# A change to a kernel

A Trainium2 kernel in raw Bass. Each change is traced through the code before it is run; then its result is given, and at the end why.

## The inputs

From the reference program:

~~~python
D_MODEL = 2048
BATCH = 1
SEQ = 256
DEPTH = 1
MEM_LEN = 256
GRID_W = 64
N_MIXERS = 4
GROUP_W = D_MODEL // N_MIXERS
ML_HEADS = 4
ML_DH = GROUP_W // ML_HEADS
ML_CHUNK = 64
ML_CONV = 3
HG_HEADS = 4
HG_DK = GROUP_W // HG_HEADS
HG_CHUNK = 16
FN_GROUPS = 4
FN_CH = GROUP_W // FN_GROUPS
NA_HEADS = 8
NA_DH = GROUP_W // NA_HEADS
NA_KH = 8
NA_KW = 16
XA_HEADS = 4
XA_DH = D_MODEL // XA_HEADS
MOE_GROUPS = 4
MOE_PER_GROUP = 8
MOE_EXPERTS = MOE_GROUPS * MOE_PER_GROUP
MOE_TOPK = 2
MOE_FF = D_MODEL // 4
MOE_BLOCK = 128
EPS = 1e-6
F32 = jnp.float32
IN_SIZES = (GROUP_W, GROUP_W, GROUP_W, GROUP_W, 4 * ML_HEADS,
            GROUP_W, GROUP_W, GROUP_W, GROUP_W, GROUP_W,
            GROUP_W,
            GROUP_W, GROUP_W, GROUP_W)
IN_W = 13 * GROUP_W + 4 * ML_HEADS
kernel_name = 'hybrid_parallel_heads_hmoe_encoder'
_drawn_inputs = setup_inputs
def setup_inputs(seed: int = 0) -> dict:
    key = jax.random.key(seed)
    ks = jax.random.split(key, 24)
    nrm = lambda k, shape, scale: jax.random.normal(k, shape, F32) * scale
    gain = lambda k, shape: 1.0 + 0.02 * jax.random.normal(k, shape, F32)
    gate_base = jnp.tile(jnp.concatenate([jnp.zeros((ML_HEADS,), F32), jnp.linspace(3.0, 6.0, ML_HEADS, dtype=F32)]), 2)
    dsc = D_MODEL ** -0.5
    return {
        'x': nrm(ks[0], (BATCH, SEQ, D_MODEL), 1.0),
        'mem': nrm(ks[1], (BATCH, MEM_LEN, D_MODEL), 1.0),
        'norm_mix': gain(ks[2], (DEPTH, D_MODEL)),
        'norm_cross': gain(ks[3], (DEPTH, D_MODEL)),
        'norm_ffn': gain(ks[4], (DEPTH, D_MODEL)),
        'norm_final': gain(ks[5], (D_MODEL,)),
        'norm_mem': gain(ks[6], (D_MODEL,)),
        'w_in': nrm(ks[7], (DEPTH, D_MODEL, IN_W), dsc),
        'mlstm_conv': nrm(ks[8], (DEPTH, ML_CONV, 2 * GROUP_W), ML_CONV ** -0.5),
        'mlstm_gate_bias': gate_base[None, :] + nrm(ks[9], (DEPTH, 4 * ML_HEADS), 0.1),
        'hgrn_lower_bound': nrm(ks[10], (DEPTH, GROUP_W), 0.1),
        'na_rpb': nrm(ks[11], (DEPTH, NA_HEADS, 2 * NA_KH - 1, 2 * NA_KW - 1), 0.05),
        'group_gain': gain(ks[12], (DEPTH, D_MODEL)),
        'w_out': nrm(ks[13], (DEPTH, D_MODEL, D_MODEL), dsc),
        'xa_wq': nrm(ks[14], (DEPTH, D_MODEL, D_MODEL), dsc),
        'xa_wk': nrm(ks[15], (DEPTH, D_MODEL, D_MODEL), dsc),
        'xa_wv': nrm(ks[16], (DEPTH, D_MODEL, D_MODEL), dsc),
        'xa_wo': nrm(ks[17], (DEPTH, D_MODEL, D_MODEL), dsc),
        'moe_router_group': nrm(ks[18], (DEPTH, D_MODEL, MOE_GROUPS), dsc),
        'moe_router_expert': nrm(ks[19], (DEPTH, D_MODEL, MOE_EXPERTS), dsc),
        'moe_w1': nrm(ks[20], (DEPTH, MOE_EXPERTS, D_MODEL, MOE_FF), dsc),
        'moe_w3': nrm(ks[21], (DEPTH, MOE_EXPERTS, D_MODEL, MOE_FF), dsc),
        'moe_w2': nrm(ks[22], (DEPTH, MOE_EXPERTS, MOE_FF, D_MODEL), MOE_FF ** -0.5),
    }
def setup_inputs(seed=0):
    import zlib
    import numpy as np
    out = dict(_drawn_inputs(seed))
    spreads = {}
    factors = {'norm_cross': 8.0, 'norm_final': 7.543, 'norm_mem': 8.0, 'na_rpb': 2.695, 'norm_ffn': 8.0}
    for name, (base, spread) in spreads.items():
        noise = np.random.default_rng([zlib.crc32(name.encode()), seed]).standard_normal(out[name].shape)
        drawn = base * np.exp(spread * noise) if base else spread * noise
        out[name] = jnp.asarray(drawn.astype(out[name].dtype))
    for name, factor in factors.items():
        out[name] = (out[name] * factor).astype(out[name].dtype)
    return out
~~~

## The kernel

This version passes the check below. Parts that the changes do not touch are left out, as marked.

~~~python
from contextlib import ExitStack
import numpy as np
import concourse.bass as bass
from concourse import mybir
ALU = mybir.AluOpType
ACT = mybir.ActivationFunctionType
AX = mybir.AxisListType
F32 = mybir.dt.float32
I32 = mybir.dt.int32
U32 = mybir.dt.uint32
U8 = mybir.dt.uint8
F32R = mybir.dt.float32r
P = 128
D = 2048
KT = D // P
T = 256
NT = T // P
GW = 512
NH = 4
CH = 4
NCH = KT // CH
RING_A = 4
FF = 512
NE = 32
NG = 4
PG = NE // NG
ECH = 4
UNIT = 2
# ... lines 29 to 36 stand in the diff
WARM = 16
WARM_ROUTE = 12
GRID_W = 64
# ... lines 40 to 48 left out
W_IN = [
# ... lines 50 to 57 left out
HG_LEVELS = 8
# ... lines 59 to 81 left out
        same = (c[:, None] // (2 * h)) == (c[None, :] // (2 * h))
# ... lines 83 to 85 left out
    before = (c[:, None] < c[None, :]) * 1.0
# ... lines 87 to 91 left out
def position_table(rpb):
# ... lines 93 to 96 left out
    rows_ = T // GRID_W
# ... lines 98 to 157 left out
def bc_last(v, n):
    return v.unsqueeze(2).to_broadcast([v.shape[0], v.shape[1], n])
def program(nc, ins, out, dbg=None):
    dbg = dbg or {}
    with ExitStack() as ctx:
        def sb(name, shape, dt=F32):
            return ctx.enter_context(nc.sbuf_tensor(name, shape, dt))
# ... lines 165 to 168 left out
        extra = Arena(sb("extra", [P, 16 * 256]))
        def at_r(name, kib, shape):
            return nc.alloc_sbuf_tensor_at(name, shape, F32R, offset=base + int(kib * 1024))
        front = sb("front", [P, 104 + 4 + KT + 16 + P])
# ... lines 173 to 178 stand in the diff
        ps = ctx.enter_context(nc.psum_tensor("ps", [P, 8, 512], F32))
        h = arena(0, NT, D)
        ring_a = [arena(16 + 8 * i, CH, 512) for i in range(RING_A)]
        w_lo = [at_r(f"w_lo{i}", 16 + 8 * i, [P, CH, 512]) for i in range(RING_A)]
        w_hi = [[at_r(f"w_hi{n}{i}", kib + 4 * i, [P, CH // 2, 512]) for i in range(4)] for n, kib in enumerate((0, 168))]
        both = {G_IN: (at_r("x_both", 48, [P, 2, KT * T]), 0, 1), "mem": (at_r("m_both", 96, [P, 2, 2 * KT * T]), 0, 0),
                G_WQ: (at_r("q_both", 10, [P, 2, 104 * 256]), 38 * 256, 1)}
# ... lines 186 to 199 left out
        x0 = arena(112, NT, D)
# ... lines 201 to 213 left out
        hmask_f = arena(180.25, 2 * (HG_LEVELS - 1) * P)
# ... lines 215 to 219 left out
        wg = arena(196.25, KT, 32)
# ... lines 221 to 245 left out
        qT = arena(80, KT, T)
        xp = [arena(128 + 2 * i, NT, T) for i in range(XA_H)]
# ... lines 248 to 253 stand in the diff
        sel = arena(103.5, NT, EB)
        xe = [arena(48, KT, EB), arena(50, KT, EB)]
        sg, hT = arena(201.5, ECH, EB), arena(201, ECH, EB)
# ... lines 257 to 260 left out
        before, ones = routec[:, 0:P], routec[:, P:2 * P]
        iota, iota1, stack = [routec[:, 2 * P + k * EB:2 * P + (k + 1) * EB] for k in range(3)]
        iotap, row1 = routec[:, 2 * P + 3 * EB:2 * P + 3 * EB + 1], routec[:, 2 * P + 3 * EB + 1:]
        r_at = [0]
        def small(*shape):
            a = r_at[0]
            r_at[0] += int(np.prod(shape))
            assert r_at[0] <= 1024
            vv = rt[:, a:r_at[0]]
            return vv.rearrange("p (a b) -> p a b", b=shape[1]) if len(shape) == 2 else vv
# ... lines 271 to 278 left out
        rank1, weight = small(NE, NT), small(NE, NT)
        count, blocks, blk_in, blk_at, rtmp = [small(NE) for _ in range(5)]
        egrp, gsum, ggate, vdif, w0, w1, negm, over_rank = [small(NT) for _ in range(8)]
# ... lines 282 to 287 stand in the diff
        loads = [0] * len(slot_kib)
        landed = []
        def whole(at):
            first = at % len(slot_kib)
            return at % 2 == 0 and 2 * len(slot_kib) <= at < len(order) - 6 and slot_kib[first + 1] == slot_kib[first] + 16
        for at in range(len(order)):
# ... lines 294 to 300 left out
        def slot_of(n, m, i):
            first = i - i % UNIT
# ... lines 303 to 309 left out
        def bank(b, *shape):
# ... lines 311 to 314 left out
            if len(shape) == 3:
# ... lines 316 to 326 stand in the diff
                  "na_s", "na_m", "na_max", "na_p", "na_r", "na_t", "na_tev", "na_o", "na_y", "y_done",
                  "xs_pe", "xs_max", "xs_p", "xs_diag", "xs_t", "xs_tev", "xs_o", "xs_oa", "xs_od",
# ... lines 329 to 339 stand in the diff
            return g * NCH + i, w_hi[0 if g < G_WO else 1]
        def dense_chunk(g, i):
            if g < G_IN:
                w, c0 = ins["w_in"][0], W_IN[g][2]
# ... lines 344 to 352 left out
        def expert_rows(e, m, i, many):
            if m < 2:
                return of_expert((g1, g3)[m], e).rearrange("(p k) n -> p k n", k=KT)[:, ECH * i:ECH * (i + many), :]
            rows_ = of_expert(g2, e).rearrange("(p c) d -> p c d", c=ECH)
            return rows_[:, i:i + many, :] if many > 1 else rows_[:, i, :]
        @block.sync
        def _(sp):
# ... lines 360 to 366 left out
            sp.dma_start(front[:], ins["front"]).then_inc(S["front_in"], 16)
            first = dense_chunk(0, 0)
            sp.dma_start(x_t[:, 0:2, :], ins["x_t"][:, 0:2, :]).then_inc(S["xt_in0"], 16)
            sp.dma_start(ring_a[0][:, 0:2, :], first[:, 0:2, :]).then_inc(S["w_first"], 16)
            sp.dma_start(x_t[:, 2:CH, :], ins["x_t"][:, 2:CH, :]).then_inc(S["xt_in1"], 16)
            sp.dma_start(ring_a[0][:, 2:CH, :], first[:, 2:CH, :]).then_inc(s_ring[0], 16)
            sp.dma_start(x_t[:, CH:2 * CH, :], ins["x_t"][:, CH:2 * CH, :]).then_inc(S["xt_in2"], 16)
            load_dense(0, (1,))
# ... lines 375 to 381 stand in the diff
            sp.wait_ge(S["gate_pe"], 1)
            sp.wait_ge(S["x_lo"], KT // 2)
            sp.dma_start(mem_t, ins["mem_t"]).then_inc(S["mem_t_in"], 16)
            load_dense(3)
            sp.dma_start(mixc, ins["c_mix"]).then_inc(S["cmix_in"], 16)
            sp.dma_start(hmask_f, ins["c_masks"]).then_inc(S["cmask_in"], 16)
# ... lines 388 to 394 stand in the diff
            used = ("up_used0", "up_used1", "dn_used")
            def load_unit(at):
                n, m, i = order[at]
                parts, many = (2, 1) if at in IN_PARTS else (1, UNIT)
                for k in range(parts):
                    if at == len(slot_kib) and k == 0:
                        sp.wait_ge(S["r_pe"], 1)
                    elif at >= len(slot_kib):
                        was_n, was_m, was_i = order[at - len(slot_kib)]
                        sp.wait_ge(S[used[was_m]], was_n * ECH + was_i + (k + 1 if parts == 2 else UNIT))
# ... lines 405 to 408 left out
            def load_over(e, n):
                sp.wait_ge(S["dn_used"], n * ECH)
# ... lines 411 to 445 left out
            for at in range(len(slot_kib), len(order)):
                if order[at] == (3, 0, 0):
                    sp.wait_ge(S["dn_used"], ECH + 1)
                    sp.dma_start(fgain, ins["norm_final"].rearrange("(a d) -> a d", a=1).to_broadcast([P, D])).then_inc(S["fgain_in"], 16)
                if at == len(order) - 1:
                    was_n, was_m, was_i = order[at - len(slot_kib)]
                    sp.wait_ge(S[used[was_m]], was_n * ECH + was_i + UNIT)
                    sp.dma_start(piece(NE - 1, 2, 2), expert_rows(NE - 1, 2, 2, 1)).then_inc(S["dn_last"], 16)
                    sp.dma_start(piece(NE - 1, 2, 3), expert_rows(NE - 1, 2, 3, 1)).then_inc(s_slot[at % len(slot_kib)], 16)
                elif whole(at):
                    was_n, was_m, was_i = order[at + 1 - len(slot_kib)]
                    sp.wait_ge(S[used[was_m]], was_n * ECH + was_i + UNIT)
                    n, m, _ = order[at]
                    sp.dma_start(piece(n, m, 0, ECH), expert_rows(n, m, 0, ECH)).then_inc(s_slot[at % len(slot_kib)], 16)
                elif not (at % 2 and whole(at - 1)):
                    load_unit(at)
            def store(k):
                for j in range(NT):
                    sp.wait_ge(S["fin_dve"], k * NT + (j + 1))
                    sp.wait_ge(S["fin_act"], k * NT + (j + 1))
                    sp.dma_start(out[0, j * P:(j + 1) * P, :], hg[:, j, :]).then_inc(S["out_done"], 16)
# ... lines 467 to 482 stand in the diff
            for s in range(2 * HG_LEVELS):
# ... lines 484 to 491 left out
            def gained(n):
                for q in (0, 2):
                    j = DONE[q][1]
                    pool.wait_ge(S["c_add"], n * 4 + (q + 1))
                    nc.gpsimd.tensor_tensor(hg[:, j, 0:1024], h[:, j, 0:1024], fgain[:, 0:1024], ALU.mult).then_inc(S["f_gain"], 1)
# ... lines 497 to 509 stand in the diff
                    if kk >= 2:
# ... lines 511 to 571 left out
            def dense_split(g, feature_major, act, part=range(NCH)):
                b0 = 2 * pair(g)
                a_hi, a_lo = act
                for i in part:
# ... lines 576 to 578 left out
                    for c in range(CH):
# ... lines 580 to 592 left out
                        else:
                            for j in range(NT):
                                o_, rows_ = ps[:, b0 + j, :], slice(j * P, (j + 1) * P)
# ... lines 596 to 599 left out
            def row_of_scales(n):
# ... lines 601 to 603 left out
                last.then_inc(S["rms_pe"], 1)
            pe.wait_ge(S["pool_step"], 1)
# ... lines 606 to 612 stand in the diff
            last.then_inc(S["gate_pe"], 1)
# ... lines 614 to 622 left out
            def ml_ready():
                pe.wait_ge(S["cmix_in"], 16)
# ... lines 625 to 846 left out
            def last_stream(j, i):
                g, (a_hi, a_lo) = G_XO + 3, split[G_XO]
                n_split, hi_ring = split_chunk(g, i)
                o_, rows_ = ps[:, 2 * pair(g) + j, :], slice(j * P, (j + 1) * P)
# ... lines 851 to 907 left out
            pe.wait_ge(S["r_dve"], 1)
# ... lines 909 to 914 left out
            def gather(n):
                pe.wait_ge(S["sel_dve"], n + 1)
                if isinstance(n, int) and n == 0:
                    pe.wait_ge(S["hn_act"], NT)
# ... lines 919 to 925 stand in the diff
                last.then_inc(S["g_pe"], 1)
            def rank_rows(n):
                if not isinstance(n, int):
# ... lines 929 to 931 left out
                else:
                    pe.wait_ge(S["pick_all"], n)
# ... lines 934 to 936 left out
                last.then_inc(S["row_pe"], 1)
# ... lines 938 to 953 left out
            def sums(n):
                if not (isinstance(n, int) and n == 0):
                    pe.wait_ge(S["e_h"], n)
                for m in range(2):
                    pe.wait_ge(S["ev_g" if m == 0 else "ev_u"], n + 1)
                    for c in range(ECH):
                        for own in HALVES:
                            last = mm(bank(2 + m, ECH, EB)[own, c, :], up_ev[:, m, c * P + own.start:c * P + own.stop], stack,
                                      start=True, stop=True)
                    last.then_inc(S["sum_g" if m == 0 else "sum_u"], 1)
            def down(n, i):
# ... lines 965 to 972 stand in the diff
                    pe.wait_ge(*arrived(n, 2, i))
                for b in range(4):
                    last = mm(ps[EB * b:EB * (b + 1), 4, :], hT[:, i, :], piece(n, 2, i)[:, b * 512:(b + 1) * 512],
                              start=(i == 0), stop=(i == ECH - 1))
                last.then_inc(S["dn_used"], 1)
# ... lines 978 to 989 stand in the diff
                        last = mm(ps[:, b0 + b, :], pick[rows_, j * P:(j + 1) * P], part[rows_, :],
                                  start=(part is d_hi), stop=(part is d_lo))
                last.then_inc(S["c_pe"], 1)
# ... lines 993 to 997 left out
            def block_n(n, back, par, then=True, counts=False):
                if counts:
                    pe.wait_ge(S["r_dve"], 4)
                    pe.wait_ge(S["c_add"], 4 * back)
                    mm(ps[:, 7, 0:2 * OVB], ones, flat(ov_rhs), start=True, stop=True).then_inc(S["r_pe"], 1)
                if back is not None:
                    products(back)
                    if then:
                        gather(n + 1)
                for i in range(ECH):
                    up(n, 0, i, par)
                if back is None and then:
                    gather(n + 1)
                for i in range(ECH):
                    up(n, 1, i, par)
                    if back is not None:
                        comb(back, i)
            def last_block(n):
                products(n - 1)
                for half in range(2):
# ... lines 1018 to 1030 stand in the diff
                block_n(n, n - 1, n % 2, counts=(n == OV_AT))
# ... lines 1032 to 1048 stand in the diff
                steps[0] += 1
                ins_.then_inc(S["act_step"], 1)
                act.wait_ge(S["act_step"], steps[0])
            def sqrt_table():
                fn(st[:, 60:61], ident[:, 0:1], ACT.Sqrt)
            def exp_table():
                fn(st[:, 60:61], ident[:, 0:1], ACT.Exp)
            def squares(src, to):
                sqrt_table()
                step(fn(to, src[:, 0, :], ACT.Square, accum_out=st[:, 0:1]))
                fn(to, src[:, 1, :], ACT.Square, accum_out=st[:, 1:2]).then_inc(S["sq_act"], 1)
            def rsqrt(w):
                calls[0] += 1
                act.wait_ge(S["var_dve"], calls[0])
                fn(st[:, 16:16 + w], st[:, 8:8 + w], ACT.Sqrt).then_inc(S["rs_act"], 1)
# ... lines 1064 to 1121 left out
            def first_high(u):
                fn(w_hi[0][u][:], ring_a[0][:, 2 * u:2 * u + 2, :], ACT.Copy).then_inc(S["w_hi"], 1)
            act.wait_ge(S["pool_step"], 1)
            fn(one_act, one_pp[:, 0:1], ACT.Copy)
            act.wait_ge(S["front_in"], 16)
            act.wait_ge(S["xt_in0"], 16)
            by_gain(x_t, split[G_IN][0], 0, range(2), "x_hi")
            act.wait_ge(S["w_first"], 16)
            first_high(0)
            act.wait_ge(S["xt_in1"], 16)
# ... lines 1132 to 1134 left out
            act.wait_ge(S["xt_in2"], 16)
            by_gain(x_t, split[G_IN][0], 0, range(CH, 2 * CH), "x_hi")
            high(0, (1,))
# ... lines 1138 to 1144 stand in the diff
                act.wait_ge(S["ml_pe_m"], hd + 1)
                for w in range(2):
# ... lines 1147 to 1160 left out
            def position_bias(m):
                act.dma_start(nbias[m % 2].rearrange("p u w -> p (u w)"), ins["na_bias"][m]).then_inc(S["bias_in0" if m % 2 == 0 else "bias_in1"], 16)
# ... lines 1163 to 1290 left out
            def xa_exp(hd):
# ... lines 1292 to 1294 left out
                for j in range(NT):
                    fn(xp[hd][:, j, :], bank(4 + hd, NT, T)[:, j, :], ACT.Exp, bias=st[:, 52 + j:53 + j], scale=st[:, 62 + j:63 + j],
                       accum_out=st[:, 54 + j:55 + j]).then_inc(S["xs_p"], 1)
# ... lines 1298 to 1369 left out
            act.wait_ge(S["r_dve"], 2)
            for j in range(NT):
                step(fn(gexp, logit[:, j, 0:NG], ACT.Exp, bias=negm[:, j:j + 1], scale=st[:, 40 + j:41 + j], accum_out=gsum[:, j:j + 1]))
            act.wait_ge(S["r_dve"], 3)
            fn(vdif, vdif, ACT.Exp).then_inc(S["r_act"], 1)
            def up_out(n, m):
                act.wait_ge(S["up_used0" if m == 0 else "up_used1"], n * ECH + ECH)
                if not (isinstance(n, int) and n == 0):
                    act.wait_ge(S["sum_g" if m == 0 else "sum_u"], n)
                fn(up_ev[:, m, :].rearrange("p (c q) -> p c q", c=ECH), ps[:, m, :].rearrange("p (q c) -> p c q", c=ECH), ACT.Copy).then_inc(S["ev_g" if m == 0 else "ev_u"], 1)
            def silu(n):
                act.wait_ge(S["sum_g"], n + 1)
                if not (isinstance(n, int) and n == 0):
                    act.wait_ge(S["e_h"], n)
                fn(flat(sg), flat(bank(2, ECH, EB)), ACT.Silu).then_inc(S["e_sg"], 1)
# ... lines 1385 to 1391 stand in the diff
                    silu(back)
                if back is not None:
# ... lines 1394 to 1434 stand in the diff
                        b = a * OVG + c
                        act.wait_ge(S["out_done"], 16 * NT)
                        first_block(b + NE)
                        finish_n(b + NE, b + 1)
                        act.wait_ge(S["out_done"], b * (16 * NT) + 32 * NT)
# ... lines 1440 to 1445 stand in the diff
                steps[0] += 1
                ins_.then_inc(S["dve_step"], 1)
                dve.wait_ge(S["dve_step"], steps[0])
            def rsqrt(w, inv):
                calls[0] += 1
                ss, var, root, r, t_ = st[:, 0:w], st[:, 8:8 + w], st[:, 16:16 + w], st[:, 24:24 + w], st[:, 32:32 + w]
                V.tensor_scalar(var, ss, inv, EPS, ALU.mult, ALU.add).then_inc(S["var_dve"], 1)
# ... lines 1453 to 1500 left out
            def wide_in_out(g, half):
                name, _, _, scale = W_IN[g]
# ... lines 1503 to 1510 left out
            def w_in_out(g, name, fm, _, scale):
# ... lines 1512 to 1520 left out
                V.scalar_tensor_tensor(buf[name], got, scale, bc_mid(x_rms, NH), ALU.mult, ALU.mult).then_inc(S["proj_b"], 1)
# ... lines 1522 to 1530 left out
            def beside(g):
                if g == 0:
                    dve.wait_ge(S["gate_pe"], 1)
# ... lines 1534 to 1540 stand in the diff
                    tap = lambda t_, c: cols[:, 80 + 8 * t_ + 4 * n + c:81 + 8 * t_ + 4 * n + c]
# ... lines 1542 to 1570 left out
            dve.wait_ge(S["front_in"], 16)
# ... lines 1572 to 1575 left out
            by_gain_low(x_t, split[G_IN], 0, range(CH, 2 * CH), "x_hi", "x_lo")
            low(0, (1,))
# ... lines 1578 to 1584 stand in the diff
            den, rden = st[:, 44:48].rearrange("p (w j) -> p w j", w=2), st[:, 48:52].rearrange("p (w j) -> p w j", w=2)
# ... lines 1586 to 1622 left out
                    V.tensor_tensor(at, at, bc_mid(mem_rms, CH), ALU.mult).then_inc(S["m_rows"], 1)
# ... lines 1624 to 1627 left out
                    V.tensor_tensor(at, at, bc_last(cols[:, 3 * KT + CH * n:3 * KT + CH * (n + 1)], T), ALU.mult).then_inc(S["m_gain"], 1)
# ... lines 1629 to 1633 left out
                    V.scalar_tensor_tensor(lo[:, ks, :], mem_t[:, ks, :], 1.0, hi[:, ks, :].bitcast(F32), ALU.mult, ALU.subtract).then_inc(S["m_lo"], 1)
# ... lines 1635 to 1639 left out
                    V.tensor_copy(x_rms, ps[:, 7, 0:T]).then_inc(S["rms_row"], 1)
# ... lines 1641 to 1663 left out
                    V.tensor_copy(mem_rms, ps[:, 7, 0:T]).then_inc(S["rms_row"], 1)
# ... lines 1665 to 1777 left out
            def newton(w):
                calls[0] += 1
                dve.wait_ge(S["rs_act"], calls[0])
                var, root, r, t_ = st[:, 8:8 + w], st[:, 16:16 + w], st[:, 24:24 + w], st[:, 32:32 + w]
# ... lines 1782 to 1798 left out
                step(V.tensor_tensor(yh, yh, buf["hg"], ALU.mult))
# ... lines 1800 to 1850 left out
            group_norm(3)
# ... lines 1852 to 1858 stand in the diff
                    if n >= 1:
# ... lines 1860 to 1930 left out
            def inverse_of(j):
                calls[0] += 1
                var, root, r, t_ = (st[:, c + j:c + j + 1] for c in (8, 16, 24, 32))
# ... lines 1934 to 1976 left out
            V.tensor_tensor(hit, hit01[:, :, 0, :], hit01[:, :, 1, :], ALU.add).then_inc(S["r_dve"], 1)
# ... lines 1978 to 1999 left out
            V.scalar_tensor_tensor(negm, gmax8[:, :, 0], -1.0, st[:, 40:42], ALU.mult, ALU.mult).then_inc(S["r_dve"], 1)
            step(V.tensor_tensor(vdif, fmax8[:, :, 1], fmax8[:, :, 0], ALU.subtract))
            V.tensor_tensor(vdif, vdif, st[:, 40:42], ALU.mult).then_inc(S["r_dve"], 1)
# ... lines 2003 to 2014 left out
            def gating(n):
                dve.wait_ge(S["e_sg"], n + 1)
                dve.wait_ge(S["sum_u"], n + 1)
                if not (isinstance(n, int) and n == 0):
# ... lines 2019 to 2037 stand in the diff
                picked(back)
                if then:
                    chosen(back + 2, ranks_of(back + 2))
                down_lo(back)
                if then:
                    tokens(back + 2, par)
                for q in range(4):
                    add(back, back, q)
            def finish_n(n, e, k):
                gating(n)
                picked(n)
                down_lo(n)
                def variance(j):
                    dve.wait_ge(S["f_sq"], k * 4 + (2 * j + 2))
                    step_f(V.tensor_tensor(st[:, j:j + 1], st[:, 44 + 2 * j:45 + 2 * j], st[:, 45 + 2 * j:46 + 2 * j], ALU.add))
                    V.tensor_scalar(st[:, 8 + j:9 + j], st[:, j:j + 1], 1.0 / D, EPS, ALU.mult, ALU.add).then_inc(S["f_var"], 1)
                def inverse(j):
                    var, root, r, t_ = (st[:, c + j:c + j + 1] for c in (8, 16, 24, 32))
                    dve.wait_ge(S["f_root"], k * NT + (j + 1))
                    step_f(V.reciprocal(r, root))
                    step_f(V.tensor_tensor(t_, r, r, ALU.mult))
                    step_f(V.scalar_tensor_tensor(t_, t_, -0.5, var, ALU.mult, ALU.mult))
                    V.scalar_tensor_tensor(r, t_, 1.5, r, ALU.add, ALU.mult).then_inc(S["f_inv"], 1)
                    dve.wait_ge(S["f_inv"], k * NT + (j + 1))
                    V.scalar_tensor_tensor(hg[:, j, 1024:], h[:, j, 1024:], r, fgain[:, 1024:], ALU.mult, ALU.mult).then_inc(S["fin_dve"], 1)
                n_step = [0]
                def step_f(ins_):
# ... lines 2065 to 2074 stand in the diff
            def over_blocks():
                one32 = ones[:, 0:NE]
                step(V.tensor_scalar(blocks, count, float(EB), None, ALU.is_gt))
# ... lines 2078 to 2083 stand in the diff
                step(V.tensor_scalar(eid, eid, float(NE - 1), None, ALU.min))
                step(V.tensor_tensor(blk_at, blk_in, blocks, ALU.subtract))
                step(V.tensor_scalar(rtmp, iota[:, 0:NE], eid, None, ALU.is_equal))
                step(V.tensor_tensor(rtmp, rtmp, blk_at, ALU.mult))
# ... lines 2088 to 2093 stand in the diff
            def over_table():
                dve.wait_ge(S["r_pe"], 3)
                ov = ps[:, 7, 0:2 * OVB]
                V.tensor_copy(table[0:1, 32:32 + OVB], ov[0:1, 0:OVB])
# ... lines 2098 to 2117 stand in the diff
                        b = a * OVG + c
                        n = b + NE
                        e = dve.value_load(table[0:1, bass.ds(b + 32, 1)], min_val=0, max_val=NE - 1)
                        V.tensor_scalar(over_rank, ranks_of(e), over_first[:, bass.ds(b, 1)], None, ALU.subtract).then_inc(S["over_dve"], 1)
# ... lines 2122 to 2147 left out
~~~

## The check

Each version is built for the chip and then run in the instruction-level simulator with its race detector on. The run must end, and the outputs must be finite and agree with the reference within bounds. A version can fail by a data race, a semaphore race, a deadlock, NaN or inf, wrong values, a read of memory that it has not written, or a refusal by the build. The simulator fills memory that was never written with NaN and refuses most reads of bytes that still belong to an earlier tile. The race detector takes semaphore waits and drains, with what follows from them, as order. Queue order serves between TensorE's matmuls and transposes, except in the row-tile case below; on another engine it does not order a compute instruction's write after an earlier compute instruction's read, whatever the distance. It also counts as data races, when nothing orders them, two engines on one PSUM bank and 32-partition quadrant, reads included; two matmuls from different row tiles of one tiling mode into one bank and quadrant; and two Pool instructions in which different Q7 cores both read or both write the same 16 partitions, the cores being counted from each operand's start partition. A wait on an engine's compute instruction covers its earlier compute instructions. Most reads of SBUF or PSUM bytes last written under another tensor's name are refused, padding included.

## Change 1, to the kernel above

~~~diff
--- before.py
+++ after.py
@@ -29,8 +29,9 @@
 IN_PARTS = (10, 11)
 EB = 32
 OVK = -(-(T - EB) // EB)
-OVB = 2 * T // (EB + 1)
-OVG = 5
+OVB = 2 * T // (EB + 1) + 1
+OVG = 4
+FAR = 4096.0
 OV_AT = 7
 assert OVB % OVG == 0
 EPS = 1e-6
@@ -173,6 +174,7 @@
         cols, gbias, ffn_gain = front[:, 0:104], front[0:NH, 104:108], front[:, 108:108 + KT]
         gate_sel, ident = front[:, 108 + KT:124 + KT], front[:, 124 + KT:124 + KT + P]
         table = sb("table", [1, 128], I32)
+        row_index = sb("row_index", [P, 1], I32)
         diag = sb("diag", [P, NT, P])
         st = sb("stats", [P, 64])
         hmask = sb("hmask", [P, 2 * (HG_LEVELS - 1) * P], U8).rearrange("p (d l t) -> p d l t", d=2, t=P)
@@ -248,6 +250,7 @@
         xpt = [arena(192 + 2 * i, NT, T) for i in range(XA_H)]
         d_hi, d_lo, pick = at_r("d_hi", 101.5, [P, 512]), at_r("d_lo", 97.5, [P, 512]), at_r("pick", 200, [P, T])
         fgain, sq_out = arena(56, D), extra(0, 1024)
+        h_rows, y_rows, y_square, o_rows, gain_rows = [extra(4 + 2 * i, 512) for i in range(5)]
         hn = arena(64, NT, D)
         hg = arena(80, NT, D)
         DONE = ((0, 0), (1, 0), (0, 1), (1, 1))
@@ -282,6 +285,8 @@
         goh4 = small(NT, 4)
         eid, first, gexp = small(1), small(1), small(4)
         ov_rhs, over_first = small(2, OVB), small(OVB)
+        row_rhs, row_info, row_part, row_at, row_sum = small(NT, 3), small(3), small(1), small(1), small(1)
+        row_var, row_root, row_inv, row_tmp = small(1), small(1), small(1), small(1)
         slot_kib = [kib + 8 * k for kib in (104, 120, 202, 80, 136, 152, 168, 184, 16, 32) for k in range(0, 2, UNIT)]
         order = load_order()
         unit_of = {unit: at for at, unit in enumerate(order)}
@@ -316,11 +321,11 @@
                 return vv.rearrange("p (a b c) -> p a b c", b=shape[1], c=shape[2])
             return vv
         S = {}
-        for n in ["xt_in0", "xt_in1", "xt_in2", "xt_in3", "w_first", "x0_in", "x_in", "mem_in", "mem_t_in", "front_in", "cmix_in", "cdft_in", "cmask_in", "wg_in",
+        for n in ["xt_in0", "xt_in1", "xt_in2", "xt_in3", "w_first", "x_in", "mem_in", "mem_t_in", "front_in", "cmix_in", "cdft_in", "cmask_in", "wg_in",
                   "bias_in0", "bias_in1", "wr_in", "fgain_in", "out_done",
                   "chunk_used", "proj_a", "proj_b", "wide_half", "wide_act", "act_step", "dve_step", "pool_step",
                   "sq_act", "var_dve", "rs_act", "diag_dve", "tp_pe", "tp_act", "tp_dve", "ts_pe", "ts_hi", "ts_lo",
-                  "w_hi", "w_lo", "x_hi", "x_lo", "m_rows", "m_gain", "m_hi", "m_lo", "rms_pe", "rms_row", "wg_dve", "hmask_dve",
+                  "w_hi", "w_lo", "x_hi", "x_lo", "m_rows", "m_gain", "m_hi", "m_lo", "rms_pe", "rms_row", "set_dve",
                   "conv_dve", "silu_act", "gate_pe", "gate_dve", "gate_act", "ml_pe_s", "ml_pe_m", "ml_arg",
                   "ml_w", "ml_sw", "ml_pv", "ml_den", "ml_y", "fn_pe", "fn_act", "fn_dve", "yv_mo", "yv_sq", "yv_dve", "yv_ln", "yv_exp",
                   "hp_act", "hp_dve", "h_sub", "h_exp", "h_mulq", "h_mulk", "h_pe", "h_cp", "h_o", "h_oev",
@@ -329,11 +334,15 @@
                   "sq_part", "rms_dve", "hn_act", "sel_dve", "over_dve",
                   "xo_half", "r_pe", "r_dve", "r_act", "g_pe", "xt_dve", "row_pe", "tab_dve",
                   "xe_dve", "up_used0", "up_used1", "dn_used", "ev_g", "ev_u", "sum_g", "sum_u", "e_sg", "e_h",
-                  "ev_d", "ev_lo", "pick_all", "c_pe", "c_add", "dn_last", "f_step", "f_sq", "f_var", "f_root", "f_inv", "f_gain", "fin_dve", "fin_act"]:
+                  "ev_d", "ev_lo", "pick_all", "c_pe", "c_add", "dn_last", "f_step", "f_sq", "f_var", "f_root", "f_inv", "f_gain", "fin_dve", "fin_act",
+                  "rows_pe", "rows_act", "rows_dve", "gain_rows", "rows_done"]:
             S[n] = sem(n)
         s_ring = [sem(f"ring_a{i}") for i in range(RING_A)]
         s_slot = [sem(f"slot{k}") for k in range(len(slot_kib))]
         block = ctx.enter_context(nc.Block())
+        over = [0]
+        def combined(n):
+            return n - 1 if over[0] else n
         w_src = {G_WK: "xa_wk", G_WV: "xa_wv", G_WO: "w_out", G_WQ: "xa_wq", G_XO: "xa_wo"}
         g1, g3, g2 = ins["moe_w1"][0], ins["moe_w3"][0], ins["moe_w2"][0]
         def split_chunk(g, i):
@@ -375,7 +384,7 @@
             sp.dma_start(x_t[:, 2 * CH:, :], ins["x_t"][:, 2 * CH:, :]).then_inc(S["xt_in3"], 16)
             load_dense(0, (2, 3))
             sp.dma_start(wg, ins["gate_w"]).then_inc(S["wg_in"], 16)
-            sp.dma_start(x0, ins["x"][0].rearrange("(j p) d -> p j d", p=P)).then_inc(S["x0_in"], 16)
+            sp.dma_start(x0, ins["x"][0].rearrange("(j p) d -> p j d", p=P)).then_inc(S["x_in"], 16)
             load_dense(1)
             sp.dma_start(mem, ins["mem"][0].rearrange("(j p) d -> p j d", p=P)).then_inc(S["mem_in"], 16)
             load_dense(2)
@@ -388,7 +397,7 @@
             load_dense(4)
             load_dense(5)
             load_dense(6)
-            sp.wait_ge(S["hmask_dve"], 1)
+            sp.wait_ge(S["set_dve"], 2)
             sp.dma_start(arena(188.25, 5 * 256), ins["c_dft"]).then_inc(S["cdft_in"], 16)
             for g in range(7, G_WO):
                 load_dense(g)
@@ -467,16 +476,20 @@
             sp.wait_ge(S["tab_dve"], 1)
             nov = sp.value_load(table[0:1, 96:97], min_val=0, max_val=OVB)
             store(0)
+            over[0] = 1
             with sp.Fori(0, OVB // OVG) as a:
                 with sp.If(a * OVG < nov):
                     with sp.Fori(0, OVG) as c:
                         b = a * OVG + c
                         e = sp.value_load(table[0:1, bass.ds(b + 32, 1)], min_val=0, max_val=NE - 1)
+                        sp.wait_ge(S["rows_done"], 16)
                         load_over(e, b + NE)
                         store(b + 1)
             sp.wait_ge(S["out_done"], 16 * NT)
+            sp.wait_ge(S["rows_done"], 16)
         @block.gpsimd
         def _(pool):
+            over[0] = 0
             nc.gpsimd.memset(one_pp, 1.0).then_inc(S["pool_step"], 1)
             nc.gpsimd.memset(gone, 1.0).then_inc(S["pool_step"], 1)
             nc.gpsimd.memset(buf["mv"][:, :, :, P:P + 1], 1.0).then_inc(S["pool_step"], 1)
@@ -497,13 +510,24 @@
             pool.wait_ge(S["fgain_in"], 16)
             pool.wait_ge(S["tab_dve"], 1)
             nov = pool.value_load(table[0:1, 96:97], min_val=0, max_val=OVB)
-            gained(NE - 1)
+            gained(NE - 2)
+            for b in range(4):
+                rows_ = slice(EB * b, EB * (b + 1))
+                last = nc.gpsimd.tensor_copy(gain_rows[rows_, :], fgain[rows_, 512 * b:512 * (b + 1)])
+            last.then_inc(S["gain_rows"], 1)
+            pool.wait_ge(S["rows_dve"], 4)
+            pool.wait_ge(S["out_done"], 16 * NT)
+            nc.gpsimd.indirect_dma_start(out.rearrange("a t (b n) -> (a t b) n", n=512),
+                                         bass.IndirectOffsetOnAxis(ap=row_index[:, 0:1], axis=0), o_rows, None,
+                                         bounds_check=4 * T - 1, oob_is_err=False).then_inc(S["rows_done"], 16)
+            over[0] = 1
             with pool.Fori(0, OVB // OVG) as a:
                 with pool.If(a * OVG < nov):
                     with pool.Fori(0, OVG) as c:
-                        gained(a * OVG + c + NE)
+                        gained(a * OVG + c + NE - 1)
         @block.tensor
         def _(pe):
+            over[0] = 0
             mm = nc.tensor.matmul
             def turn(n, src, part=range(KT // 2)):
                 for kk in part:
@@ -606,7 +630,7 @@
             for _ in range(WARM):
                 mm(ps[:, 7, 0:P], one_pp, one_pp, start=True, stop=True)
             dense_split(0, W_IN[0][1], split[G_IN])
-            pe.wait_ge(S["wg_dve"], 1)
+            pe.wait_ge(S["set_dve"], 1)
             for k in range(KT):
                 own = slice(32 * (k % 4), 32 * (k % 4) + 32)
                 last = mm(ps[own, 4, 0:T], wg[:, k, :], x_t[:, k, :], start=(k < 4), stop=(k >= KT - 4))
@@ -919,7 +943,7 @@
                 elif isinstance(n, int) and n == 1:
                     pe.wait_ge(S["xe_dve"], 1)
                 else:
-                    pe.wait_ge(S["pick_all"], n - 1 if isinstance(n, int) else n)
+                    pe.wait_ge(S["pick_all"], n - 1)
                 for j in range(NT):
                     for b in range(4):
                         last = mm(ps[EB * b:EB * (b + 1), 5, :], sel[:, j, :], hn[:, j, 512 * b:512 * (b + 1)], start=(j == 0), stop=(j == NT - 1))
@@ -965,8 +989,8 @@
                 if i == 0:
                     pe.wait_ge(S["e_h"], n + 1)
                     if not (isinstance(n, int) and n == 0):
-                        pe.wait_ge(S["ev_d"], n)
-                        pe.wait_ge(S["ev_lo"], n)
+                        pe.wait_ge(S["ev_d"], combined(n))
+                        pe.wait_ge(S["ev_lo"], combined(n))
                 if isinstance(n, int) and n == NE - 1 and i == 2:
                     pe.wait_ge(S["dn_last"], 16)
                 else:
@@ -978,12 +1002,12 @@
             def comb(n, q, b0=6, behind=0, at=None):
                 u, j = (q // 2, q % 2) if at is None else at
                 if q == 0:
-                    pe.wait_ge(S["pick_all"], n + 1)
-                    pe.wait_ge(S["ev_lo"], n + 1)
+                    pe.wait_ge(S["pick_all"], combined(n) + 1)
+                    pe.wait_ge(S["ev_lo"], combined(n) + 1)
                 if isinstance(n, int) and n == OV_AT - 1 and q == 0:
                     pe.wait_ge(S["tab_dve"], 1)
                 if not (isinstance(n, int) and 4 * n + q <= behind):
-                    pe.wait_ge(S["c_add"], n * 4 + (q - behind))
+                    pe.wait_ge(S["c_add"], combined(n) * 4 + (q - behind))
                 for part in (d_hi, d_lo):
                     for b in range(2):
                         rows_ = slice(EB * (2 * u + b), EB * (2 * u + b + 1))
@@ -1018,13 +1042,32 @@
                     for i in (2 * half, 2 * half + 1):
                         up(n, 0, i, n % 2)
                     for q in (2 * half, 2 * half + 1):
-                        comb(n - 1, q)
+                        comb(n - 1, q, at=DONE[q])
                 for i in range(ECH):
                     up(n, 1, i, n % 2)
             def finish_n(n):
                 products(n)
                 for q in range(4):
                     comb(n, q, 6 - 6 * (q % 2), 1, DONE[q])
+            def last_rows(n):
+                sums(n)
+                pe.wait_ge(S["c_add"], 4 * n)
+                pe.wait_ge(S["pick_all"], n)
+                pe.wait_ge(S["r_dve"], 5)
+                for j in range(NT):
+                    for b in range(4):
+                        rows_ = slice(EB * b, EB * (b + 1))
+                        mm(ps[rows_, 5, :], sel[:, j, :], h[:, j, 512 * b:512 * (b + 1)], start=(j == 0), stop=(j == NT - 1))
+                for j in range(NT):
+                    for b in range(4):
+                        last = mm(ps[EB * b:EB * (b + 1), 6, 0:3], sel[:, j, :], row_rhs[:, j, :], start=(j == 0), stop=(j == NT - 1))
+                last.then_inc(S["rows_pe"], 1)
+                for i in range(ECH):
+                    down(n, i)
+                pe.wait_ge(S["rows_act"], 2)
+                for b in range(4):
+                    last = mm(ps[EB * b:EB * (b + 1), 7, 0:1], stack, row_sum, start=True, stop=True)
+                last.then_inc(S["rows_pe"], 1)
             gather(0)
             block_n(0, None, 0)
             for n in range(1, NE - 1):
@@ -1032,17 +1075,20 @@
             pe.wait_ge(S["tab_dve"], 1)
             nov = pe.value_load(table[0:1, 96:97], min_val=0, max_val=OVB)
             last_block(NE - 1)
-            finish_n(NE - 1)
+            last_rows(NE - 1)
+            over[0] = 1
             with pe.Fori(0, OVB // OVG) as a:
                 with pe.If(a * OVG < nov):
                     with pe.Fori(0, OVG) as c:
                         b = a * OVG + c
-                        pe.wait_ge(S["c_add"], b * 4 + 4 * NE)
+                        pe.wait_ge(S["c_add"], b * 4 + 4 * NE - 4)
+                        pe.wait_ge(S["rows_dve"], 4)
                         gather(b + NE)
                         block_n(b + NE, None, 0, then=False)
                         finish_n(b + NE)
         @block.scalar
         def _(act):
+            over[0] = 0
             fn = nc.scalar.activation
             steps, calls = [0], [0]
             def step(ins_):
@@ -1138,7 +1184,7 @@
             act.wait_ge(S["xt_in3"], 16)
             by_gain(x_t, split[G_IN][0], 0, range(2 * CH, KT), "x_hi")
             high(0, (2, 3))
-            act.wait_ge(S["x0_in"], 16)
+            act.wait_ge(S["x_in"], 16)
             squares(x0, squared)
             rsqrt(NT)
             def ml_decays(hd):
@@ -1385,7 +1431,7 @@
             def down_out(n):
                 act.wait_ge(S["dn_used"], n * ECH + ECH)
                 if not (isinstance(n, int) and n == 0):
-                    act.wait_ge(S["c_pe"], n * 4)
+                    act.wait_ge(S["c_pe"], combined(n) * 4)
                 fn(d_hi[:], ps[:, 4, :], ACT.Copy).then_inc(S["ev_d"], 1)
             def block_n(n, back):
                 if back is not None:
@@ -1394,41 +1440,67 @@
                     down_out(back)
                 up_out(n, 0)
                 up_out(n, 1)
+            def square(n, k, q):
+                u, j = DONE[q]
+                act.wait_ge(S["c_add"], combined(n) * 4 + (q + 1))
+                if not (isinstance(k, int) and q == 0):
+                    act.wait_ge(S["f_sq"], k * 4 + q)
+                fn(sq_out, h[:, j, 1024 * u:1024 * (u + 1)], ACT.Square, accum_out=st[:, 44 + q:45 + q]).then_inc(S["f_sq"], 1)
+            def root(k, j):
+                act.wait_ge(S["f_var"], k * NT + (j + 1))
+                fn(st[:, 16 + j:17 + j], st[:, 8 + j:9 + j], ACT.Sqrt).then_inc(S["f_root"], 1)
+            def scaled(k, j):
+                act.wait_ge(S["f_inv"], k * NT + (j + 1))
+                act.wait_ge(S["f_gain"], k * NT + (j + 1))
+                fn(hg[:, j, 0:1024], hg[:, j, 0:1024], ACT.Copy, scale=st[:, 24 + j:25 + j]).then_inc(S["fin_act"], 1)
             def finish_n(n, k):
                 silu(n)
                 sqrt_table()
                 down_out(n)
-                def square(q):
-                    u, j = DONE[q]
-                    act.wait_ge(S["c_add"], n * 4 + (q + 1))
-                    if not (isinstance(k, int) and q == 0):
-                        act.wait_ge(S["f_sq"], k * 4 + q)
-                    fn(sq_out, h[:, j, 1024 * u:1024 * (u + 1)], ACT.Square, accum_out=st[:, 44 + q:45 + q]).then_inc(S["f_sq"], 1)
-                def root(j):
-                    act.wait_ge(S["f_var"], k * NT + (j + 1))
-                    fn(st[:, 16 + j:17 + j], st[:, 8 + j:9 + j], ACT.Sqrt).then_inc(S["f_root"], 1)
-                def scaled(j):
-                    act.wait_ge(S["f_inv"], k * NT + (j + 1))
-                    act.wait_ge(S["f_gain"], k * NT + (j + 1))
-                    fn(hg[:, j, 0:1024], hg[:, j, 0:1024], ACT.Copy, scale=st[:, 24 + j:25 + j]).then_inc(S["fin_act"], 1)
-                square(0)
-                square(1)
-                root(0)
-                square(2)
-                square(3)
-                scaled(0)
-                root(1)
-                scaled(1)
+                square(n, k, 0)
+                square(n, k, 1)
+                root(k, 0)
+                square(n, k, 2)
+                square(n, k, 3)
+                scaled(k, 0)
+                root(k, 1)
+                scaled(k, 1)
+            def last_block(n):
+                silu(n - 1)
+                sqrt_table()
+                down_out(n - 1)
+                square(n - 1, 0, 0)
+                square(n - 1, 0, 1)
+                up_out(n, 0)
+                root(0, 0)
+                square(n - 1, 0, 2)
+                square(n - 1, 0, 3)
+                scaled(0, 0)
+                root(0, 1)
+                scaled(0, 1)
+                fn(st[:, 60:61], ident[:, 0:1], ACT.Silu)
+                up_out(n, 1)
+            def last_rows(n):
+                silu(n)
+                sqrt_table()
+                act.wait_ge(S["rows_pe"], 1)
+                fn(h_rows, ps[:, 5, :], ACT.Copy).then_inc(S["rows_act"], 1)
+                act.wait_ge(S["rows_dve"], 2)
+                fn(y_square, y_rows, ACT.Square, accum_out=row_sum).then_inc(S["rows_act"], 1)
+                act.wait_ge(S["rows_dve"], 3)
+                fn(row_root, row_var, ACT.Sqrt).then_inc(S["rows_act"], 1)
             def first_block(n):
                 up_out(n, 0)
                 up_out(n, 1)
             first_block(0)
             block_n(1, 0)
-            with act.Fori(2, NE) as e:
+            with act.Fori(2, NE - 1) as e:
                 block_n(e, e - 1)
+            last_block(NE - 1)
             act.wait_ge(S["tab_dve"], 1)
             nov = act.value_load(table[0:1, 96:97], min_val=0, max_val=OVB)
-            finish_n(NE - 1, 0)
+            last_rows(NE - 1)
+            over[0] = 1
             with act.Fori(0, OVB // OVG) as a:
                 with act.If(a * OVG < nov):
                     with act.Fori(0, OVG) as c:
@@ -1440,6 +1512,7 @@
                         fn(st[:, 60:61], ident[:, 0:1], ACT.Copy)
         @block.vector
         def _(dve):
+            over[0] = 0
             V = nc.vector
             steps, calls, norms = [0], [0], [0]
             def step(ins_):
@@ -1534,7 +1607,7 @@
                     V.tensor_tensor(g16, ps[:, 4, 0:T], x_rms, ALU.mult).then_inc(S["gate_dve"], 1)
                 if g == 5:
                     dve.wait_ge(S["cmask_in"], 16)
-                    V.tensor_copy(hmask.rearrange("p d l t -> p (d l t)"), hmask_f).then_inc(S["hmask_dve"], 1)
+                    V.tensor_copy(hmask.rearrange("p d l t -> p (d l t)"), hmask_f).then_inc(S["set_dve"], 1)
                 if g in (1, 2):
                     dve.wait_ge(S["proj_b"], 2)
                     n, (raw, dst) = g - 1, (("mq", "q"), ("mk", "k"))[g - 1]
@@ -1578,7 +1651,7 @@
             by_gain_low(x_t, split[G_IN], 0, range(2 * CH, KT), "x_hi", "x_lo")
             low(0, (2,))
             dve.wait_ge(S["wg_in"], 16)
-            V.tensor_tensor(wg, wg, bc_last(cols[:, 0:KT], 32), ALU.mult).then_inc(S["wg_dve"], 1)
+            V.tensor_tensor(wg, wg, bc_last(cols[:, 0:KT], 32), ALU.mult).then_inc(S["set_dve"], 1)
             low(0, (3,))
             row_scale()
             V.tensor_copy(st[:, 40:42], st[:, 24:26]).then_inc(S["rms_dve"], 1)
@@ -1852,7 +1925,7 @@
             low(G_WO, (2,))
             turned_lo(0, split[G_WO][1], split[G_WO][0], 4, part=(6, 7))
             low(G_WO, (3,))
-            dve.wait_ge(S["x_in"], 16)
+            dve.wait_ge(S["x_in"], 32)
             def add_groups(g0, turned_, *args, first=0):
                 for n in range(first, 5):
                     low(g0 + n, (0, 1) if n < 4 else (0,))
@@ -2019,19 +2092,19 @@
                     dve.wait_ge(S["dn_used"], n * ECH)
                 V.tensor_tensor(flat(hT), flat(bank(3, ECH, EB)), flat(sg), ALU.mult).then_inc(S["e_h"], 1)
             def picked(n):
-                dve.wait_ge(S["row_pe"], n + 1)
+                dve.wait_ge(S["row_pe"], combined(n) + 1)
                 if not (isinstance(n, int) and n == 0):
-                    dve.wait_ge(S["c_pe"], n * 4)
+                    dve.wait_ge(S["c_pe"], combined(n) * 4)
                 V.tensor_scalar(pick[:], ps[:, 5, 0:T], row1, None, ALU.is_equal).then_inc(S["pick_all"], 1)
             def down_lo(n):
-                dve.wait_ge(S["ev_d"], n + 1)
+                dve.wait_ge(S["ev_d"], combined(n) + 1)
                 if not (isinstance(n, int) and n == 0):
-                    dve.wait_ge(S["c_pe"], n * 4)
+                    dve.wait_ge(S["c_pe"], combined(n) * 4)
                 V.tensor_tensor(d_lo[:], ps[:, 4, :], d_hi[:].bitcast(F32), ALU.subtract).then_inc(S["ev_lo"], 1)
             def add(n, e, q, b0=6, at=None):
                 u, j = (q // 2, q % 2) if at is None else at
                 hv = h[:, j, 1024 * u:1024 * (u + 1)]
-                dve.wait_ge(S["c_pe"], n * 4 + (q + 1))
+                dve.wait_ge(S["c_pe"], combined(n) * 4 + (q + 1))
                 V.scalar_tensor_tensor(hv, flat(ps[:, b0:b0 + 2, :]), weight_of(e, j), hv, ALU.mult, ALU.add).then_inc(S["c_add"], 1)
             def block_n(back, par, then=True):
                 gating(back)
@@ -2065,10 +2138,11 @@
                     n_step[0] += 1
                     ins_.then_inc(S["f_step"], 1)
                     dve.wait_ge(S["f_step"], k * (2 * 4) + n_step[0])
+                bank_of = (6, 6, 6, 6) if isinstance(n, int) else (6, 0, 6, 0)
                 for q in range(3):
-                    add(n, e, q, 6 - 6 * (q % 2), DONE[q])
+                    add(n, e, q, bank_of[q], DONE[q])
                 variance(0)
-                add(n, e, 3, 0, DONE[3])
+                add(n, e, 3, bank_of[3], DONE[3])
                 inverse(0)
                 variance(1)
                 inverse(1)
@@ -2078,6 +2152,9 @@
                 for k in range(2, OVK + 1):
                     step(V.tensor_scalar(rtmp, count, float(k * EB), None, ALU.is_gt))
                     step(V.tensor_tensor(blocks, blocks, rtmp, ALU.add))
+                step(V.tensor_reduce(eid, blocks, AX.X, ALU.add))
+                step(V.tensor_scalar(eid, eid, 0.0, None, ALU.is_gt))
+                step(V.tensor_tensor(blocks[:, NE - 1:NE], blocks[:, NE - 1:NE], eid, ALU.add))
                 step(V.tensor_tensor_scan(blk_in, one32, blocks, 0.0, ALU.mult, ALU.add))
                 step(V.tensor_scalar(rtmp, blk_in, iotap, None, ALU.is_le))
                 step(V.tensor_reduce(eid, rtmp, AX.X, ALU.add))
@@ -2088,6 +2165,8 @@
                 step(V.tensor_reduce(first, rtmp, AX.X, ALU.add))
                 step(V.tensor_tensor(first, iotap, first, ALU.subtract))
                 step(V.tensor_scalar(first, first, float(EB), float(EB), ALU.mult, ALU.add))
+                step(V.tensor_scalar(rtmp[:, 0:1], eid, float(NE - 1), -float(EB), ALU.is_equal, ALU.mult))
+                step(V.tensor_tensor(first, first, rtmp[:, 0:1], ALU.add))
                 for k, col_ in enumerate((eid, first)):
                     last = V.tensor_scalar(ov_rhs[:, k, :], ident[:, 0:OVB], col_, None, ALU.mult)
                 last.then_inc(S["r_dve"], 1)
@@ -2098,20 +2177,51 @@
                 V.tensor_copy(table[0:1, 96:97], blk_in[0:1, NE - 1:NE])
                 V.tensor_copy(over_first, ov[:, OVB:2 * OVB]).then_inc(S["tab_dve"], 1)
                 dve.wait_ge(S["tab_dve"], 1)
+            def row_columns():
+                V.tensor_copy(row_rhs[:, :, 0], weight[:, NE - 1, :])
+                V.tensor_copy(row_rhs[:, 0, 1:2], iotap)
+                V.tensor_scalar(row_rhs[:, 1, 1:2], iotap, float(P), None, ALU.add)
+                V.memset(row_rhs[:, :, 2:3], 1.0)
+                step(V.tensor_tensor(row_part, iotap, row1, ALU.subtract))
+                V.tensor_scalar(row_part, row_part, 1.0 / EB, None, ALU.mult).then_inc(S["r_dve"], 1)
+            def last_rows(n):
+                gating(n)
+                dve.wait_ge(S["r_dve"], 5)
+                dve.wait_ge(S["rows_pe"], 1)
+                step(V.tensor_copy(row_info, ps[:, 6, 0:3]))
+                step(V.scalar_tensor_tensor(row_at, row_info[:, 1:2], 4.0, row_part, ALU.mult, ALU.add))
+                step(V.tensor_scalar(row_tmp, row_info[:, 2:3], -FAR, FAR + 1.0 / EB, ALU.mult, ALU.add))
+                step(V.tensor_tensor(row_at, row_at, row_tmp, ALU.add))
+                V.tensor_copy(row_index[:], row_at).then_inc(S["rows_dve"], 1)
+                dve.wait_ge(S["rows_act"], 1)
+                dve.wait_ge(S["dn_used"], (n + 1) * ECH)
+                V.scalar_tensor_tensor(y_rows, ps[:, 4, :], row_info[:, 0:1], h_rows, ALU.mult, ALU.add).then_inc(S["rows_dve"], 1)
+                dve.wait_ge(S["rows_pe"], 2)
+                V.tensor_scalar(row_var, ps[:, 7, 0:1], 1.0 / D, EPS, ALU.mult, ALU.add).then_inc(S["rows_dve"], 1)
+                dve.wait_ge(S["rows_act"], 3)
+                step(V.reciprocal(row_inv, row_root))
+                step(V.tensor_tensor(row_tmp, row_inv, row_inv, ALU.mult))
+                step(V.scalar_tensor_tensor(row_tmp, row_tmp, -0.5, row_var, ALU.mult, ALU.mult))
+                step(V.scalar_tensor_tensor(row_inv, row_tmp, 1.5, row_inv, ALU.add, ALU.mult))
+                dve.wait_ge(S["gain_rows"], 1)
+                dve.wait_ge(S["rows_dve"], 2)
+                V.scalar_tensor_tensor(o_rows, y_rows, row_inv, gain_rows, ALU.mult, ALU.mult).then_inc(S["rows_dve"], 1)
             for n in range(7):
                 block_n(n, n % 2)
                 if n == 4:
                     over_blocks()
                 if n == OV_AT - 2:
                     over_table()
+                    row_columns()
             with dve.Fori(0, NE // 2 - 5) as e:
                 block_n(e * 2 + 7, 1)
                 block_n(e * 2 + 8, 0)
             block_n(NE - 3, 1)
-            block_n(NE - 2, 0, False)
             dve.wait_ge(S["fgain_in"], 16)
             nov = dve.value_load(table[0:1, 96:97], min_val=0, max_val=OVB)
-            finish_n(NE - 1, NE - 1, 0)
+            finish_n(NE - 2, NE - 2, 0)
+            last_rows(NE - 1)
+            over[0] = 1
             with dve.Fori(0, OVB // OVG) as a:
                 with dve.If(a * OVG < nov):
                     with dve.Fori(0, OVG) as c:
~~~

### Trace

1. Hunks in order.
- `OVB` 15 → 16, `OVG` 4, `FAR`.
- New tensor `row_index`; five `extra(4 + 2*i, 512)` views (`h_rows`, `y_rows`, `y_square`, `o_rows`, `gain_rows`); nine new `small` slices.
- Semaphores: `x0_in` merged into `x_in`; `wg_dve` and `hmask_dve` into `set_dve`; new `rows_pe`, `rows_act`, `rows_dve`, `gain_rows`, `rows_done`.
- `over`/`combined(n)` shift the counts inside the overflow loops by one.
- SP: waits on `set_dve` 2 and `rows_done` 16.
- Pool: `gained(NE-2)`, four copies into `gain_rows`, an indirect scatter into `out`.
- PE: `gather` waits `n - 1`; `last_block` combines in `DONE` order; `last_rows` uses banks 2, 3, 5, 6, 4, 7.
- ACT: loop ends at `NE - 1`; new `last_block` with a bare Silu into `st[:, 60:61]`; `last_rows`.
- DVE: `x_in` 32, `bank_of`, `over_blocks` additions, `row_columns`, `last_rows`, `finish_n(NE-2, NE-2, 0)`.

2. Constants. 512 // 33 + 1 = 16 and 16 % 4 = 0. The table's expert ids take columns 32..47; `ps[:, 7, 0:32]` fits. `extra` holds 16 KiB: `sq_out` takes 0–4, the new views 4–14. The `small` total grows by 14 + 3 = 17 floats; part of the list is left out, so the sum against 1024 cannot be formed.

3. `x_in`. The `x0` load adds 16, and ACT waits for 16. The DVE's old wait on `x_in` 16 shows a second load, in omitted lines. Could it be in flight with the first? SP waits on `gate_pe` and `set_dve` 2 along the way. `set_dve` 2 comes from DVE `beside(5)`, after `row_scale()`, but the position of the second load is not printed. `h` occupies arena 0–16, and no more can be settled from the printed lines.

4. `set_dve`. Both increments come from the DVE: the `wg` multiply early, the `hmask` copy at `g == 5`. PE waits for 1 and SP for 2, which matches that order. Other former waiters on `hmask_dve` do not appear in the diff.

5. Counts at the tail, with n = 31.
- DVE combines blocks 0..6, 7..28, 29 and then `finish_n(30, 30, 0)`: `c_add` ends at 124 and `pick_all` at 31.
- PE `last_rows` waits `c_add` 124, `pick_all` 31 and `r_dve` 5 (`row_columns` makes the fifth increment). All are reachable.
- Pool `gained(30)` waits 121 and 123. In `DONE` order, q = 0 is (0,0) and q = 2 is (0,1), the halves it reads.
- `bank_of` is (6,6,6,6) for integer n, matching `comb(n-1, q, at=DONE[q])` with `b0=6` and `behind=0`, so each comb waits for the previous add.
- `rows_dve` runs 1..4, `rows_act` 1..3, `rows_pe` 1..2. PE 1 → ACT 1 → DVE 2 → ACT 2 → PE 2 → DVE 3 → ACT 3 → DVE 4 → Pool: no cycle.

6. Is there a cycle in ACT `last_block`? `square(30,0,2)` needs `c_add` 123. PE issues combs 2 and 3 after `up(31,0,2..3)` and before `up(31,1,·)`, so 123 arrives without `up_out(n,1)`. `root(0,0)` needs DVE `variance(0)`, which follows three adds; those need only PE. `up_out(31,0)` needs `up_used0` 128, given before comb 2. The chain runs through.

7. PSUM in `last_rows`.
- Bank 5: `pick_all` 31 covers the DVE's last read.
- Banks 6 and 7: `c_add` 124 covers the adds. The DVE reads bank 6 after `rows_pe` 1 and bank 7 after `rows_pe` 2.
- Bank 4: `down(31,0)` waits `ev_d` and `ev_lo` 31, `over[0]` being 0.
- Each `b` writes its own quadrant, so the `start` flags clear only their own groups.

8. The new ACT instruction and its neighbours. In `last_block` the writes to `st[:, 60:61]` are `sqrt_table()` after `silu(n-1)`, and then the bare `fn(st[:, 60:61], ident[:, 0:1], ACT.Silu)`. Between those two lies `act.wait_ge(S["f_sq"], k*4+q)`, a wait on ACT's own later squares, which covers the first write. After the Silu come `up_out(n,1)`, then `silu(31)` and `sqrt_table()`, which writes `st[:, 60:61]` again. Is that second write ordered after the Silu write? `silu(31)` waits `sum_g` 32. PE `sums(31)` runs m = 0 after `ev_g` 32, which `up_out(31,0)` raised before the Silu. It also waits `e_h` 31, from `gating(30)`, earlier still. The waits `tab_dve` and `up_used1` carry no later ACT instruction, and `ev_u` 32 feeds `sum_u`, which ACT awaits at 31. No wait on ACT covers the Silu before the Sqrt write: an unordered write after write on one engine. The check grants queue order only between TensorE's matmuls and transposes, except in the row-tile case; it names write after read for other engines and is not explicit on this pair. A possible race.

9. Pool copies. `tensor_copy(gain_rows[rows_, :], fgain[rows_, 512*b:...])` for b = 0..3 runs with no wait between the four. The check counts Q7 cores from each operand's start partition, and counts a race where different cores both read the same 16 partitions.
- `gained(30)` reads `fgain[:, 0:1024]` from partition 0: core k reads partitions 16k..16k+15.
- Copy b = 0 reads partitions 0–31 with cores 0 and 1, the same cores.
- Copy b = 1 reads `fgain[32:64, 512:1024]`. Counted from start partition 32, cores 0 and 1 take partitions 32–47 and 48–63. In `gained`, cores 2 and 3 read those same bytes, columns 512..1023 lying inside 0..1023.
- Is there an order? Between the last `tensor_tensor` of `gained` (increments `f_gain`) and the copies Pool has no wait at all. Its earlier waits, `c_add` 121 and 123, come from DVE adds that do not depend on `f_gain`. The Trainium skill, GPSIMD Engine Reference, states that consecutive Pool instructions are no barrier between Q7 cores.
The pair is unordered on every schedule and meets the check's rule exactly.

10. Remaining places, briefly.
- Scatter: waits `rows_dve` 4 and `out_done` 32, so it follows `store(0)`; empty slots get index ≥ 4096 > 1023 and are skipped. SP waits `rows_done` before the end.
- `row_columns` reads `weight[:, 31, :]` after block 5; its writer is in omitted lines.
- `row_index` converts an fp32 value; its exactness depends on `row1`, whose contents are not printed.
- `y_rows` reads `row_info`, written under `step`. `row_var` is read by the DVE after `rows_act` 3, which follows `rows_dve` 3.
- Overflow counts: the first trip has `combined(32)` = 31, consistent with 124 and 31.

11. Weighing. No deadlock appears in the counts. The Pool pair in step 9 is certain on every schedule and is reached once `c_add` hits 123, ahead of the possible ACT write pair of step 8. The forecast is a data race between `gained(NE - 2)` and the `gain_rows` copy at partitions 32–63 on `fgain`.

Verdict before the run: it fails with a data race (chance of passing: 14 in 100).

### Result

The version failed with a data race.

~~~text
RaceCondition: Serialization hazard (Pool instruction with Q7 core 2 reading SBUF partitions 32-47 then Pool instruction with Q7 core 0 reading SBUF partitions 32-47): the earlier instruction is Pool instruction #26 and engine Pool is only synchronized with Pool instructions through #24 when the current instruction issues; two Q7 cores both reading, or both writing, the same 16 SBUF partitions at the same time can corrupt data and hang the Pool engine (seen on trn2 hardware). Make the Pool engine wait for the earlier instruction's completion before it issues the current one.
Earlier instruction:
I-764 :  PL TensorTensor wait:S[c_add]>=123 out=[dt.float32@arena_set+22528:[[51712, 128], [1, 1024]]] in=[dt.float32@arena_set+2048:[[51712, 128], [1, 1024]], dt.float32@arena_set+14336:[[51712, 128], [1, 1024]]] op=AluOpType.mult  update:S[f_gain]++1
Current instruction:
I-766 :  PL TensorCopy out=[dt.float32@extra_set+134144:[[4096, 32], [1, 512]]] in=[dt.float32@arena_set+1669632:[[51712, 32], [1, 512]]] 
~~~

## Trying a fix

Step 9 found it: #26 is the second multiply of `gained(NE - 2)`, and core 2 and I-766's core 0 read `fgain` partitions 32-47, with Pool ordered only through #24. The repair must await `f_gain` 2 before the copies. Step 8's unordered ACT writes get a `step`.

~~~diff
--- before.py
+++ after.py
@@ -512,4 +512,5 @@
             nov = pool.value_load(table[0:1, 96:97], min_val=0, max_val=OVB)
             gained(NE - 2)
+            pool.wait_ge(S["f_gain"], 2)
             for b in range(4):
                 rows_ = slice(EB * b, EB * (b + 1))
@@ -1479,5 +1480,5 @@
                 root(0, 1)
                 scaled(0, 1)
-                fn(st[:, 60:61], ident[:, 0:1], ACT.Silu)
+                step(fn(st[:, 60:61], ident[:, 0:1], ACT.Silu))
                 up_out(n, 1)
             def last_rows(n):
~~~

`gained(NE - 2)` raises `f_gain` exactly twice, so count 2 is reachable and covers both multiplies. The copies read disjoint partition ranges, and `rows_dve` 4 follows `gain_rows` 1 before Pool multiplies again. The `step` uses a counter outside every printed `Fori` loop, provided no left-out `Fori` loop contains one. Reuse of arena bytes and index conversion remain the risks; a pass is likelier than not. Chance of passing: 80 in 100.

The patched version passed the check.

The run confirms that the patched version passes; it was not run on a chip. `pool.wait_ge(S["f_gain"], 2)` cures the reported hazard and gives up the overlap of the multiplies with the copies. The `step` round the Silu write orders it before the later Sqrt write and makes ACT wait there; no run tested it alone, so its need is not proven. Its count assumed that no left-out `Fori` loop holds a `step`.

## Why change 1 failed

The deciding rule comes from the check: two Q7 cores, counted from each operand's start partition, must not both read, or both write, the same 16 partitions unordered. `gained` also stands in the passing kernel. There both of its multiplies start at partition 0, so each partition kept its core, and no `gain_rows` copy followed.

The message says that the hazard can corrupt data and hang the Pool engine, as seen on trn2 hardware.

The trace in hindsight. The forecast was right, and step 9 decided it. The rule needs shared partitions, not shared columns.

Step 2 is false in "grows by 14 + 3 = 17 floats": the nine slices take 6 + 3 + 7 = 16, and the larger `OVB` adds 3, so 19.

Steps 2, 3, 4 and 10 rested partly on left-out lines. The patched version keeps `x_in`, `set_dve`, the `small` slices and the `row_index` arithmetic unchanged, which settles those doubts for the simulator only. Whether the check would report step 8's pair was not run, since the patch ordered it.

To carry over. When a change adds or moves a Pool compute instruction, count the cores of each operand from that operand's start partition. Compare reads with reads and writes with writes in every Pool instruction that is not ordered against it. Where different cores serve the same 16 partitions, the earlier instruction must be complete before the later one issues, by a wait or a drain that covers it.
